# A change to a kernel

A Trainium2 kernel in Tile for eight cores. Each change is traced through the code before it is run; then its result is given, and at the end why.

## The inputs

From the reference program:

~~~python
D_MODEL = 1024
BATCH = 1
SEQ = 1024
DEPTH = 1
GRID_W = 64
CTX_LEN = 256
EPS = 1e-6
HY_WIDTH = D_MODEL // 2
HY_ORDER = 2
SHORT_CONV = 3
FILT_BANDS = 8
FILT_EMB = 1 + 2 * FILT_BANDS
FILT_HIDDEN = 64
DECAY_TARGET = 1e-2
FAST_DECAY_PCT = 0.3
SLOW_DECAY_PCT = 1.5
NA_HEADS = 8
NA_HEAD_DIM = 64
NA_WIDTH = NA_HEADS * NA_HEAD_DIM
NA_WIN_H = 8
NA_WIN_W = 16
NA_COL_BLOCK = 16
NA_COL_BAND = 32
N_EXPERTS = 16
EC_CAPACITY = 2
D_FF_EXPERT = 2816
COL_Q = 3 * HY_WIDTH
COL_K = COL_Q + NA_WIDTH
COL_V = COL_K + NA_WIDTH
COL_G_HY = COL_V + NA_WIDTH
COL_G_NA = COL_G_HY + D_MODEL
P_IN = COL_G_NA + D_MODEL
kernel_name = 'hybrid_hyena_natten_ec_dit_block'
~~~

The reference program's inputs, by name, type and shape, before any split over the cores:

~~~text
x: bfloat16 [1, 1024, 1024]
c: bfloat16 [1, 1024]
ctx: bfloat16 [1, 256, 1024]
c_ctx: bfloat16 [1024]
w_mod: bfloat16 [1, 1024, 6144]
b_mod: bfloat16 [1, 6144]
norm1_g: bfloat16 [1, 1024]
norm2_g: bfloat16 [1, 1024]
w_in: bfloat16 [1, 1024, 5120]
b_in: bfloat16 [1, 5120]
hy_short_w: bfloat16 [1, 3, 1536]
hy_short_b: bfloat16 [1, 1536]
hy_skip: bfloat16 [1, 2, 512]
filt_w1: bfloat16 [1, 17, 64]
filt_b1: bfloat16 [1, 64]
filt_w2: bfloat16 [1, 64, 64]
filt_b2: bfloat16 [1, 64]
filt_w3: bfloat16 [1, 64, 2048]
filt_freq: bfloat16 [1, 64]
na_rpb: bfloat16 [1, 8, 15, 31]
w_branch_hy: bfloat16 [1, 512, 1024]
w_branch_na: bfloat16 [1, 512, 1024]
w_out: bfloat16 [1, 1024, 1024]
w_router: bfloat16 [1, 1024, 16]
w_gate: bfloat16 [1, 16, 1024, 2816]
w_up: bfloat16 [1, 16, 1024, 2816]
w_down: bfloat16 [1, 16, 2816, 1024]
final_g: bfloat16 [1024]
~~~

## The kernel

This version passes the check below. Parts that the changes do not touch are left out, as marked.

~~~python
import math
from contextlib import ExitStack
import numpy as np
import ml_dtypes
import concourse.bass as bass
import concourse.tile as tile
from concourse import mybir
from concourse.kernels.custom_comms.mesh import (
    tile_mesh_allgather_device,
    tile_mesh_alltoall_device,
)
F32 = mybir.dt.float32
BF = mybir.dt.bfloat16
ACT = mybir.ActivationFunctionType
OP = mybir.AluOpType
AX = mybir.AxisListType
GROUPS = [list(range(8))]
L8 = ("core_a", "core_b", "hbm")
EPS = 1e-6
NEG = -1.0e30
def dbg(tc, name, ap):
    pass
def input_shard_spec():
    return {
        "w_mod": (None, None, L8),
        "b_mod": (None, L8),
        "hy_skip": (None, None, L8),
        "na_rpb": (None, L8, None, None),
        "w_gate": (None, L8, None, None),
        "w_up": (None, L8, None, None),
        "w_down": (None, L8, None, None),
    }
# ... lines 33 to 59 left out
def _ivm(s):
    return 16 + 2 * s + (2 if s > 3 else 0)
def _feats():
    L = 1024
    pos = np.arange(L, dtype=np.float64)
    t = pos / (L - 1)
    om = 2.0 * math.pi * pos / L
    bands = np.linspace(1e-4, 7, 8)
    ang = om[:, None] * bands[None]
    return np.concatenate([t[:, None], np.cos(ang), -np.sin(ang)], -1).T.astype(np.float32).copy()
def _deltas():
    mx = math.log(1e-2) / 0.3
    mn = math.log(1e-2) / 1.5
    d = -np.abs(np.linspace(mn, mx, 512)) / 1023.0
    return np.tile(d.reshape(8, 1, 64), (1, 128, 1)).astype(np.float32)
def _nat_consts():
    bf = ml_dtypes.bfloat16
    G = np.zeros((31, 127), np.float32)
# ... lines 78 to 90 left out
def kernel(tc, ins, outs):
# ... lines 92 to 105 left out
    iota_d = nc.inline_tensor(np.tile(np.arange(128), (128, 1)).astype(ml_dtypes.bfloat16), name="iota_tab")
# ... lines 107 to 114 left out
    def psum_phase(bufs):
        if "es" in ps_state:
            ps_state["es"].close()
        ps_state["es"] = ExitStack()
        ps_state["pool"] = ps_state["es"].enter_context(tc.psum_pool(name="psp", bufs=1))
        ps_state["bufs"] = bufs
    PS_WIDE = dict(mm=2, tp=2, na=1)
    PS_CONV = dict(mm=1, tp=1, na=2)
    cvp = es.enter_context(tc.psum_pool(name="cvp", bufs=1))
    psum_phase(PS_WIDE)
    def bank(tag, dt=F32):
        n = 2 if tag == "na" else 1
        pool, bufs = (cvp, 2) if tag == "cv" else (ps_state["pool"], ps_state["bufs"][tag])
        return pool.tile([128, (512 if dt == F32 else 1024) * n], dt, name=tag + "_ps", tag=tag, bufs=bufs)
    wg, wu, wd = ins["w_gate"], ins["w_up"], ins["w_down"]
    chunks, loads = {}, []
    FGS = [(4 * i, min(4, 22 - 4 * i)) for i in range(6)]
    order = []
    for e in range(2):
        for i in range(6):
            order += [(e, "g", i), (e, "u", i)]
        order += [(e, "d", i) for i in range(6)]
    wpools = {}
    SLOTS = ["A"] * 2 + ["B"] * 8 + ["C"] * 3
    SYNC = mybir.DependencyInfo(mybir.DependencyClass.Sync, mybir.DependencyReason.DATA)
    NOSYNC = mybir.DependencyInfo(mybir.DependencyClass.NoSync, mybir.DependencyReason.DATA)
    def load_next(after=()):
        i = len(loads)
        e, kind, fg = order[i]
        f0, nf = FGS[fg]
        t = wpools[SLOTS[i % 13]].tile([128, 4096], BF, name="wch", tag="wch")
        if kind == "d":
            v = t[:, 0 : 1024 * nf].rearrange("p (f n) -> p f n", f=nf)
            src = wd[0, e, 128 * f0 : 128 * (f0 + nf), :].rearrange("(f p) n -> p f n", p=128)
        else:
            v = t[:, 0 : 1024 * nf].rearrange("p (k n) -> p k n", k=8)
            src = (wg if kind == "g" else wu)[0, e, :, 128 * f0 : 128 * (f0 + nf)].rearrange("(k p) n -> p k n", p=128)
        ins_ = nc.sync.dma_start(out=v, in_=src)
        for a in after:
            tc.add_manual_dep(ins_.ins, a.ins.name, SYNC)
        loads.append(ins_)
        chunks[order[i]] = v
    id32 = keep.tile([128, 128], F32, name="id32")
    id16 = keep.tile([128, 128], BF, name="id16")
    cols = keep.tile([128, 51], F32, name="cols")
    modall = keep.tile([128, 8, 12], F32, name="modall")
    sc = keep.tile([128, 64], F32, name="sc")
    gT = keep.tile([128, 16, 128], F32, name="gT")
    wr = keep.tile([128, 8, 16], BF, name="wr")
    GWt = {}
    GWt["wrs"] = keep.tile([128, 8, 16], F32, name="wrs")
    GWt["lgB"] = keep.tile([128, 16], F32, name="lgB")
    triU = keep.tile([128, 128], F32, name="triU")
    io128 = keep.tile([128, 128], BF, name="io128")
    ones16 = keep.tile([128, 128], BF, name="ones16")
    mhalf = keep.tile([128, 1], F32, name="mhalf")
    zero16 = keep.tile([128, 128], BF, name="zero16")
    triB = keep.tile([128, 128], BF, name="triB")
# ... lines 173 to 180 left out
    xTo = T1.tile([128, 8, 128], BF, name="xTo")
    wloads = []
    N1, N2, FG, BG, BO, SW, SB = 0, 8, 16, 24, 40, 43, 49
    fbv = E2.tile([3, 2, 64], BF, name="fbv")
    for i, nm in enumerate(("filt_b1", "filt_b2", "filt_freq")):
        nc.gpsimd.dma_start(out=fbv[i : i + 1, 0, :], in_=ins[nm][:])
    nc.vector.tensor_copy(fbv[:, 1, :], fbv[:, 0, :])
    gt = pC.tile([31, 127], BF, name="gt")
    nc.gpsimd.dma_start(out=gt[:], in_=g_d[:])
    maskt = pC.tile([128, 64], BF, name="maskt")
    nc.gpsimd.dma_start(out=maskt[:], in_=mask_d[:])
    rpb = pC.tile([15, 31], BF, name="rpb")
    nc.gpsimd.dma_start(out=rpb[:], in_=ins["na_rpb"][0, 0])
    vecA = T1.tile([22, 128], BF, name="vecA")
    vecB = T1.tile([51, 128], BF, name="vecB")
    nc.gpsimd.memset(vecB[:], 0.0)
    rows = lambda t: t.rearrange("(k p) -> k p", p=128)
    drow = E2.tile([128, 64], F32, name="drow")
    nc.sync.dma_start(out=drow[:], in_=delt_d[bass.ds(pid, 1)].rearrange("a p o -> (a p) o"))
    tpos = E2.tile([128, 8], F32, name="tpos")
# ... lines 201 to 205 left out
    wmod = T1.tile([128, 8, 768], BF, name="wmod", tag="wm")
    nc.sync.dma_start(out=wmod[:], in_=ins["w_mod"][0].rearrange("(k p) n -> p k n", p=128))
    xt = T1.tile([128, 8, 1024], BF, name="xt", tag="t16")
# ... lines 209 to 213 left out
    featT = E2b.tile([17, 1024], F32, name="featT", tag="fe")
    fw1 = E2.tile([17, 64], BF, name="fw1")
    fw2 = E2.tile([128, 64], BF, name="fw2")
    fw3 = E2.tile([128, 4, 64], BF, name="fw3")
# ... lines 218 to 226 left out
    skrow = E2.tile([1, 128], BF, name="skrow")
# ... lines 228 to 248 left out
    wraw = T1a.tile([128, 8, 384], BF, name="wraw")
# ... lines 250 to 252 left out
    dfw = pC.tile([128, 16, 128], F32, name="dfw")
    nc.sync.dma_start(out=dfw[:], in_=dft_d[:, 0:16])
    ctxt = T1a.tile([128, 2, 1024], BF, name="ctxt", tag="ctxt")
# ... lines 256 to 263 left out
    with tc.high_priority():
        pv = bank("tp", BF)
        nc.tensor.transpose(pv[:, 0:22], vecA[:], id16[0:22, 0:22])
        colsA = T1.tile([128, 22], F32, name="colsA")
        nc.vector.tensor_copy(colsA[:], pv[:, 0:22])
        csig = T1.tile([128, 16], F32, name="csig")
        nc.scalar.activation(csig[:], colsA[:, 0:16], ACT.Tanh, scale=0.5)
        nc.vector.tensor_scalar(csig[:], csig[:], 0.5, 0.5, OP.mult, OP.add)
        nc.vector.tensor_mul(csig[:], csig[:], colsA[:, 0:16])
        csp = T1.tile([128, 8, 2, 2], BF, name="csp")
# ... lines 274 to 283 left out
        modown = T1.tile([128, 6, 2], F32, name="modown")
        modt = T1.tile([128, 6, 2, 2], F32, name="modt")
        nc.vector.tensor_copy(modt[:].rearrange("p a b c -> p (a b c)"), pm[:, 0:24])
        nc.vector.tensor_add(modown[:], modt[:, :, :, 0], modt[:, :, :, 1])
        mo_ = nc.vector.tensor_add(modown[:], modown[:], colsA[:, 16:22].unsqueeze(2).to_broadcast([128, 6, 2]))
    tile_mesh_allgather_device(
        tc, modall[:], modown[:].rearrange("p a b -> p (a b)"), "R p f -> S p R f", replica_groups=GROUPS
    )
    for ld in wloads:
        tc.add_manual_dep(ld.ins, mo_.ins.name, SYNC)
    mod = modall[:].rearrange("p r (a b) -> p (r a) b", b=2)
    def mcol(j, w=0):
        return mod[:, j, w : w + 1]
    dec = E2.tile([128, 8, 64], F32, name="dec")
    for b in range(8):
        nc.scalar.activation(dec[:, b], drow[:], ACT.Exp, scale=tpos[:, b : b + 1])
    fbc = E2.tile([128, 3], F32, name="fbc")
    pfb = bank("tp", BF)
    nc.tensor.transpose(pfb[:, 0:3], fbv[:].rearrange("a h n -> a (h n)"), id16[0:3, 0:3])
    nc.vector.tensor_copy(fbc[:], pfb[:, 0:3])
    fw1f = E2.tile([17, 64], F32, name="fw1f")
    nc.vector.tensor_copy(fw1f[:], fw1[:])
    fw2f = E2.tile([128, 64], F32, name="fw2f")
    nc.gpsimd.tensor_copy(fw2f[:], fw2[:])
    TWO_PI_HI = 6.28125
    TWO_PI_LO = 2 * math.pi - 6.28125
    MAGIC = 12582912.0
    def sin_layer(mms, bcol, name):
        h = E2.tile([128, 512], F32, name=name)
        ps = bank("mm")
        for g, (w, m) in enumerate(mms):
            nc.tensor.matmul(ps[64 * g : 64 * g + 64, :], w, m, start=True, stop=True)
        nc.vector.tensor_scalar(h[:], ps[:], fbc[:, bcol : bcol + 1], fbc[:, 2:3], OP.add, OP.mult)
        kk = E2.tile([128, 512], F32, name="kk", tag="kk")
# ... lines 318 to 326 left out
    xT = T1a.tile([128, 8, 1024], BF, name="xT")
    cT = T1a.tile([128, 8, 256], BF, name="cT")
    ssq = T1.tile([128, 10], F32, name="ssq")
    junk = T1.tile([128, 1024], BF, name="junk", tag="junk")
    def xsrc(b):
        return xt[:, b, :] if b < 8 else ctxt[:, b - 8, :]
    def xpose(b):
        ptt = bank("tp", BF)
        for k in range(8):
            nc.tensor.transpose(ptt[:, 128 * k : 128 * k + 128], xsrc(b)[:, 128 * k : 128 * k + 128], id16[:])
        dst = xT[:, :, 128 * b : 128 * b + 128] if b < 8 else cT[:, :, 128 * (b - 8) : 128 * (b - 8) + 128]
        (nc.vector.tensor_copy if b in (1, 4, 7) else nc.scalar.copy)(dst, ptt[:].rearrange("p (k t) -> p k t", k=8))
    def sumsq(b):
        nc.scalar.activation(junk[:], xsrc(b), ACT.Square, accum_out=ssq[:, b : b + 1])
    for b in range(8):
        xpose(b)
    h2h = E2.tile([128, 512], BF, name="h2h")
    h2l = E2.tile([128, 512], BF, name="h2l")
    nc.scalar.copy(h2h[:], h2f[:])
    nc.vector.tensor_sub(h2l[:], h2f[:], h2h[:])
    FU = E2.tile([128, 2, 8, 128], F32, name="FU")
    FUv = FU[:].rearrange("p a b (o n) -> p a b o n", o=2)
    for q in range(4):
        ps = bank("cv")
        for i in range(2):
            b = 2 * q + i
            g = 64 * (b // 4)
            for m, h_ in enumerate((h2h, h2l)):
                nc.tensor.matmul(
                    ps[:, 256 * i : 256 * i + 256], h_[g : g + 64, 128 * (b % 4) : 128 * (b % 4) + 128],
# ... lines 357 to 367 left out
    Fs = E2.tile([128, 8, 128], F32, name="Fs")
    fl3 = lambda t: t.rearrange("p b n -> p (b n)")
    nc.vector.tensor_add(Fs[:], FU[:, 0], FU[:, 1])
    nc.gpsimd.tensor_sub(FU[:, 0], FU[:, 0], FU[:, 1])
    pv = bank("na", BF)
    nc.tensor.transpose(pv[:, 0:51], vecB[:], id16[0:51, 0:51])
    nc.vector.tensor_copy(cols[:], pv[:, 0:51])
# ... lines 375 to 377 left out
    shp = T1.tile([128, 8, 2, 2], BF, name="shp")
    nc.vector.tensor_copy(shp[:, :, :, 0], mod[:, 0:8, :])
    nc.vector.tensor_sub(shp[:, :, :, 1], mod[:, 0:8, :], shp[:, :, :, 0])
    Whi = T1a.tile([128, 8, 384], BF, name="Whi")
    Wlo = T1a.tile([128, 8, 384], BF, name="Wlo")
    for k in range(8):
        nc.scalar.activation(Whi[:, k], wraw[:, k], ACT.Copy, scale=sc[:, k : k + 1])
        nc.vector.scalar_tensor_tensor(Wlo[:, k], wraw[:, k], sc[:, k : k + 1], Whi[:, k], OP.mult, OP.subtract)
    pz = bank("na")
    for g in range(3):
        for k in range(8):
# ... lines 389 to 392 left out
    zbt = T1.tile([128, 3, 2, 2], F32, name="zbt")
    nc.vector.tensor_copy(zbt[:].rearrange("p a b c -> p (a b c)"), pz[:, 0:12])
    zb = pC.tile([128, 3, 2], F32, name="zb")
    nc.vector.tensor_add(zb[:], zbt[:, :, :, 0], zbt[:, :, :, 1])
    nc.vector.tensor_add(zb[:], zb[:], cols[:, BO : BO + 3].unsqueeze(2).to_broadcast([128, 3, 2]))
    nzb = T1.tile([128, 3], F32, name="nzb")
    nc.vector.tensor_scalar(nzb[:], zb[:, :, 0], -1.0, None, OP.mult)
    swc = T1.tile([128, 2], F32, name="swc")
# ... lines 401 to 406 left out
    z3 = T1.tile([128, 3, 1026], F32, name="z3", tag="t16")
    zA, zB, zC = z3[:, 0], z3[:, 1], z3[:, 2]
    QQ = pC.tile([128, 1024], BF, name="QQ")
    KH = pC.tile([128, 1280], BF, name="KH")
    KL = pC.tile([128, 1280], BF, name="KL")
    vT_ = pC.tile([128, 1280], BF, name="vT_")
    uA = T1.tile([128, 1024], F32, name="uA", tag="wm")
    uB = T1.tile([64, 1024], F32, name="uB", tag="uB")
    vT = pC.tile([128, 8, 64], F32, name="vT")
    x1t = pC.tile([128, 8, 64], F32, name="x1t")
    x2t = pC.tile([128, 8, 64], F32, name="x2t")
    rr = T1.tile([128, 10], F32, name="rr")
    hbg = keep.tile([128, 16], F32, name="hbg")
    nc.vector.tensor_scalar(hbg[:], cols[:, BG : BG + 16], 0.5, None, OP.mult)
    rB = T1a.tile([128, 1280], F32, name="rB")
    def proj(g, hf, tag, ps=None):
        po = ps[:, 512 * hf : 512 * hf + 512] if ps is not None else None
        if ps is None:
            ps = bank(tag)
            po = ps[:]
        for i in range(16):
            k = i % 8
            w = (Whi if i < 8 else Wlo)[:, k, 128 * g : 128 * g + 128]
            nc.tensor.matmul(po, w, xT[:, k, 512 * hf : 512 * hf + 512], start=i == 0, stop=i == 15)
        return ps
    def zevac(ps, g, hf):
        o = 1 if g < 2 else 0
        sl = slice(o + 512 * hf, o + 512 * hf + 512)
        z = (zA, zB, zC)[g]
        nc.vector.tensor_mul(z[:, sl], ps, rB[:, 512 * hf : 512 * hf + 512])
    def shortconv(g, z, u, P):
        w0 = SW + 3 * g
        V = nc.vector
        V.tensor_copy(z[:, 0:1], nzb[:, g : g + 1])
        V.tensor_copy(z[:, 1025:1026], nzb[:, g : g + 1])
        nc.scalar.activation(
            u[:], z[0:P, 1:1025], ACT.Identity, bias=swc[0:P, g : g + 1], scale=cols[0:P, w0 + 1 : w0 + 2]
        )
        for d, o in ((0, 0), (2, 2)):
            w = cols[0:P, w0 + d : w0 + d + 1]
            V.scalar_tensor_tensor(u[:], z[0:P, o : o + 1024], w, u[:], OP.mult, OP.add)
    def row_stats(b0, b1, tag="na"):
        r_ = rr[:, b0:b1]
        nc.vector.tensor_scalar(r_, ssq[:, b0:b1], 1.0 / 1024, EPS, OP.mult, OP.add)
# ... lines 451 to 470 left out
        ps = bank("mm")
# ... lines 472 to 477 left out
    for hf in range(2):
        zevac(proj(2, hf, "tp")[:], 2, hf)
    for b in (8, 9):
        xpose(b)
        sumsq(b)
    row_stats(8, 10, "tp")
    Wc = T1a.tile([128, 8, 2, 128], BF, name="Wc", tag="ctxt")
    ct_ = T1.tile([128, 256], F32, name="ct_")
    wct = T1.tile([128, 8, 128], F32, name="wct", tag="hxf")
# ... lines 487 to 494 left out
    def stage1_even(U, A, B, A0, A8, tmp):
        V = nc.vector
# ... lines 497 to 512 left out
    def stage1_odd(U, A, B, tmp, t2):
        V = nc.vector
        p2, m2 = tmp[:, 2], tmp[:, 6]
        X = t2[:, 0:4]
# ... lines 517 to 522 left out
        E = t2[:, 8:16]
# ... lines 524 to 535 left out
    KR = pC.tile([128, 8, 2, 128], F32, name="KR")
    KW = pC.tile([128, 8, 128], F32, name="KW")
    ftmp = E2b.tile([128, 12, 128], F32, name="ftmp", tag="ftmp")
    ft2w = E2b.tile([128, 18, 128], F32, name="ft2", tag="ft2")
    ft2 = ft2w[:, 0:16]
    for part, U in ((0, Fs[:]), (1, FU[:, 0])):
        fe = E2b.tile([128, 2, 4, 128], F32, name="fe", tag="fe")
        fo = E2b.tile([128, 2, 4, 128], F32, name="fo", tag="fo")
# ... lines 544 to 576 left out
    zq = T1.tile([128, 1], F32, name="zq")
    kf = T1.tile([128, 1280], F32, name="kf", tag="wm")
# ... lines 579 to 590 left out
    div = E2b.tile([128, 18, 128], F32, name="div", tag="ft2")
# ... lines 592 to 594 left out
    qf = T1.tile([128, 1024], F32, name="qf", tag="uB")
    ql = T1.tile([128, 1024], BF, name="ql", tag="junk")
    bc8 = lambda t: t.unsqueeze(2).to_broadcast([128, 8, 128])
    G = nc.gpsimd
    hxf = T1.tile([128, 8, 128], F32, name="hxf", tag="hxf")
    def f_hxf():
        G.tensor_mul(hxf[:], xTo[:], rBo[:].unsqueeze(1).to_broadcast([128, 8, 128]))
        G.tensor_mul(hxf[:], hxf[:], bc8(sc[:, 0:8]))
        G.tensor_add(hxf[:], hxf[:], bc8(mod[:, 0:8, 0]))
    def f_hx():
        hxh = NAp.tile([128, 8, 128], BF, name="hxh")
        hxl = NAp.tile([128, 8, 128], BF, name="hxl")
        st["hx"] = (hxh, hxl)
        nc.scalar.copy(hxh[:], hxf[:])
        G.tensor_sub(hxl[:], hxf[:], hxh[:])
    def f_x2():
        shortconv(1, zB, uB, 64)
        ps = bank("mm")
        for b in range(8):
            nc.tensor.transpose(ps[:, 64 * b : 64 * b + 64], uB[:, 128 * b : 128 * b + 128], id32[0:64, 0:64])
        nc.scalar.copy(x2t[:], ps[:].rearrange("p (b n) -> p b n", b=8))
    def f_q():
        nc.scalar.activation(qf[hs], zB[hs, 1:1025], ACT.Identity, bias=zq[hs], scale=0.125)
        nc.scalar.copy(QQ[hs], qf[hs])
        nc.gpsimd.tensor_sub(ql[hs], qf[hs], QQ[hs])
        nc.sync.dma_start(out=QQ[lw], in_=ql[hs])
    def f_gate(q):
        def f():
# ... lines 623 to 633 left out
            for i in range(4):
                j = 4 * q + i
                nc.scalar.activation(
                    gT[:, j], ps[:, 128 * i : 128 * i + 128], ACT.Tanh, bias=hbg[:, j : j + 1], scale=0.5
                )
            nc.gpsimd.tensor_scalar(gT[:, 4 * q : 4 * q + 4], gT[:, 4 * q : 4 * q + 4], 0.5, 0.5, OP.mult, OP.add)
        return f
    def f_vtk():
        ps = bank("tp", BF)
        for b in range(10):
            nc.tensor.transpose(
                ps[:, 64 * b : 64 * b + 64], vT_[hs, 128 * b : 128 * b + 128], id16[hs, 64:128]
            )
        nc.vector.tensor_copy(vtk[:], ps[:, 0:512].rearrange("p (b n) -> p b n", b=8))
        nc.vector.tensor_copy(vck[:], ps[:, 512:640].rearrange("p (b n) -> p b n", b=2))
    def f_gw():
        T2c_s.close()
        E2b_s.close()
        T1_s.close()
        wpools["A"] = es.enter_context(tc.sbuf_pool(name="wA", bufs=2))
        GW = G_s.enter_context(tc.sbuf_pool(name="GW", bufs=1))
        for nm in ("RCh", "RCn"):
            GWt[nm] = GW.tile([128, 8, 128], BF, name=nm)
        for nm in ("WH", "WN", "WO"):
            GWt[nm] = GW.tile([128, 8, 1024], BF, name=nm)
        GWt["mf"] = GW.tile([128, 8, 128], F32, name="mf")
        GWt["mt"] = GW.tile([128, 4, 128], F32, name="mt")
        GWt["mh"] = GW.tile([128, 8, 128], BF, name="mh")
        GWt["ml"] = GW.tile([128, 8, 128], BF, name="ml")
        GWt["xo"] = GW.tile([128, 1024], BF, name="xo")
# ... lines 664 to 670 left out
    def hl_send(src, rc, tg):
        snd = NAp.tile([128, 8, 128], BF, name="snd_" + tg, tag="snd")
        hl = NAp.tile([128, 8, 2, 64], BF, name="hl_" + tg, tag="hl")
        nc.scalar.copy(hl[:, :, 0, :], src[:])
        nc.vector.tensor_sub(hl[:, :, 1, :], src[:], hl[:, :, 0, :])
        pt_ = bank("cv" if tg == "h" else "tp", BF)
        for b in range(8):
            nc.tensor.transpose(pt_[:, 128 * b : 128 * b + 128], hl[:, b].rearrange("p a n -> p (a n)"), id16[:])
        nc.vector.tensor_copy(snd[:], pt_[:].rearrange("p (b t) -> p b t", b=8))
        if tg == "h":
            f_gw()
        tile_mesh_alltoall_device(tc, GWt[rc][:], snd[:], replica_groups=GROUPS)
    def f_merge(W_, rc, q, tag):
        ps = bank(tag)
        for i in range(4):
            j = 4 * q + i
            for R in range(8):
                nc.tensor.matmul(
                    ps[:, 128 * i : 128 * i + 128], GWt[W_][:, R, 128 * j : 128 * j + 128],
                    GWt[rc][:, R], start=R == 0, stop=R == 7,
                )
        return ps[:].rearrange("p (i t) -> p i t", i=4)
    def f_ma(q):
        def f():
            sl = slice(4 * q, 4 * q + 4)
            nc.vector.tensor_mul(GWt["mf"][:, sl], f_merge("WH", "RCh", q, "cv"), gT[:, sl])
        return f
    G_s = ExitStack()
    st = {}
    def f_na_a(b):
        def f():
# ... lines 702 to 706 left out
            Tf = Tt[:].rearrange("p j k -> p (j k)")[:, 64 * j0 : 64 * j0 + nk]
            pss = bank("na")
            qs = slice(128 * b, 128 * b + 128)
            for lo_, hi_, k0 in ((0, 512, 64 * kr0), (512, nk, 64 * kr0 + 512), (nk, nk + 256, 1024)):
# ... lines 711 to 718 left out
            mx = NAp.tile([128, 1], F32, name="mx", tag="mx", bufs=2)
            nc.vector.reduce_max(mx[:], pss[:, 0 : nk + 256], AX.X, negate=True)
            Pm = NAp.tile([128, 832], BF, name="Pm", tag="Pm", bufs=2)
            sm = NAp.tile([128, 1], F32, name="sm", tag="sm", bufs=2)
# ... lines 723 to 725 left out
    def f_na_b(b):
        def f():
# ... lines 728 to 734 left out
            for i in range(2):
                segs.append((nk + 128 * i, 128, vck[:, i, :]))
            ptp = bank("tp", BF)
            for i, (s0, n, _) in enumerate(segs):
                nc.tensor.transpose(ptp[0:n, 128 * i : 128 * i + 128], Pm[:, s0 : s0 + n], id16[:])
            PT = NAp.tile([128, 7, 128], BF, name="PT", tag="PT", bufs=2)
            if interior:
# ... lines 742 to 747 left out
            po_ = bank("cv")[:, 0:64]
            for i, (s0, n, vv) in enumerate(segs):
                nc.tensor.matmul(po_, PT[0:n, i, :], vv, start=i == 0, stop=i == len(segs) - 1)
            nc.scalar.activation(nat[:, b, :], po_, ACT.Copy, scale=sm[:, 0:1])
        return f
    def long_conv(U, o, mulT, Y):
        V = nc.vector
        tmp = T2.tile([128, 12, 64], F32, name="ctmp", tag="ctmp")
        t2 = T2.tile([128, 16, 64], F32, name="ct2", tag="ct2")
        TR = [T2.tile([128, 4, 3, 64], F32, name="TR%d" % g, tag="TR%d" % g) for g in range(2)]
        YT = E2b.tile([128, 2, 4, 3, 64], F32, name="YT", tag="ftmp")
        YT = [YT[:, g] for g in range(2)]
        ZZ = E2b.tile([128, 2, 4, 2, 64], F32, name="ZZ", tag="fo")
        ZZ = [ZZ[:, g] for g in range(2)]
# ... lines 762 to 782 left out
        def pointwise(g, P):
            T = T2.tile([128, 2, 4, 2, 64], F32, name="pwt", tag="pwt")
            V.tensor_mul(T[:, 0], P, KR[:, 4 * g : 4 * g + 4, :, ko])
            V.tensor_mul(T[:, 1], P, KW[:, 4 * g : 4 * g + 4, ko].unsqueeze(2).to_broadcast([128, 4, 2, 64]))
            V.tensor_sub(YT[g][:, :, 0], T[:, 0, :, 0], T[:, 1, :, 1])
            V.tensor_add(YT[g][:, :, 1], T[:, 1, :, 0], T[:, 0, :, 1])
            V.tensor_scalar(YT[g][:, :, 2], YT[g][:, :, 0], -1.0, None, OP.mult)
# ... lines 790 to 816 left out
        cw = T2.tile([128, 16, 64], F32, name="cw", tag="ct2")
# ... lines 818 to 824 left out
        q8 = E2b.tile([128, 16, 64], F32, name="q8", tag="fe")
# ... lines 826 to 833 left out
        S_p = T2.tile([128, 2, 2, 64], F32, name="S_p", tag="S_p")
        S_m = T2.tile([128, 2, 2, 64], F32, name="S_m", tag="S_m")
# ... lines 836 to 868 left out
    y1 = T2.tile([128, 8, 64], F32, name="y1")
    y2 = T2.tile([128, 8, 64], F32, name="y2")
    for _ in long_conv(vT, 0, x1t, y1):
        pass
    pB = bank("na")
    for hf in range(2):
        proj(1, hf, None, pB)
        zevac(pB[:, 512 * hf : 512 * hf + 512], 1, hf)
    f_q()
    rpT = pC.tile([31, 16], BF, name="rpT")
    TB0 = pC.tile([128, 16, 64], BF, name="T0")
    TB1 = pC.tile([128, 16, 64], BF, name="T1")
    vtk = pC.tile([128, 8, 64], BF, name="vtk")
    vck = pC.tile([128, 2, 64], BF, name="vck")
    def f_tb():
        prp = bank("tp", BF)
        nc.tensor.transpose(prp[0:31, 0:15], rpb[:], id16[0:15, 0:15])
        nc.vector.memset(rpT[:], 0.0)
        nc.scalar.copy(rpT[:, 0:15], prp[0:31, 0:15])
        nc.gpsimd.memset(TB0[:], 0.0)
        for half in range(2):
            ps = bank("tp")
            nc.tensor.matmul(
                ps[0:64, :], id16[:, 0:64], maskt[:, 32 * half : 32 * half + 32].unsqueeze(2).to_broadcast([128, 32, 16]),
# ... lines 893 to 906 left out
    vrow = T1.tile([32, 128], F32, name="vrow")
    vcol = T1.tile([128, 4, 8], F32, name="vcol")
    for i, c_ in enumerate((mod[:, 16:24, 0], sc[:, 16:24], mod[:, 24:32, 0], mod[:, 40:48, 0])):
        nc.gpsimd.tensor_copy(vcol[:, i], c_)
    ps = bank("tp")
    nc.tensor.transpose(ps[0:32, 0:128], vcol[:].rearrange("p a b -> p (a b)"), id32[:])
    nc.scalar.copy(vrow[:], ps[0:32, 0:128])
    drp = es.enter_context(tc.tile_pool(name="drp", bufs=1, space=bass.MemoryType.DRAM))
    drow_ = drp.tile([4, 1024], F32, name="drow_")
    nc.gpsimd.dma_start(out=drow_[:].rearrange("v (k p) -> (v k) p", p=128), in_=vrow[:])
    for i, nm in enumerate(("g1B", "s2B", "shB")):
        GWt[nm] = rowsP.tile([128, 1024], F32, name=nm, tag=nm)
# ... lines 919 to 923 left out
    for _ in cv2:
        pass
    nc.vector.tensor_copy(xTo[:], xT[:, :, bass.ds(pid_v * 128, 128)])
    rBo = T1.tile([128, 128], F32, name="rBo")
# ... lines 928 to 933 left out
    nat = NAp.tile([128, 8, 64], F32, name="nat")
    wgt = NAp.tile([128, 8, 2048], BF, name="wgt")
    def ld_wgt(h):
        nc.sync.dma_start(
            out=wgt[:, :, 1024 * h : 1024 * h + 1024],
            in_=w_in[0, :, 3072 + 1024 * h : 4096 + 1024 * h].rearrange("(k p) n -> p k n", p=128),
        )
# ... lines 941 to 958 left out
    ps = bank("mm")
# ... lines 960 to 974 left out
    h2all = keepB.tile([128, 8, 1024], BF, name="h2all")
    x1k = keepB.tile([128, 1024], F32, name="x1k")
    wpools["B"] = es.enter_context(tc.sbuf_pool(name="wB", bufs=8, side="right"))
    for i in range(6):
        load_next([loads[-2]])
    mf, mt, mh, ml = (GWt[n] for n in ("mf", "mt", "mh", "ml"))
    T3_s = ExitStack()
    T3 = T3_s.enter_context(tc.sbuf_pool(name="T3", bufs=1))
    for q in range(2):
        sl = slice(4 * q, 4 * q + 4)
        nc.vector.tensor_mul(mt[:], f_merge("WN", "RCn", q, "mm"), gT[:, 8 + 4 * q : 12 + 4 * q])
        nc.vector.tensor_add(mf[:, sl], mf[:, sl], mt[:])
        last = nc.scalar.copy(mh[:, sl], mf[:, sl])
        nc.vector.tensor_sub(ml[:, sl], mf[:, sl], mh[:, sl])
    dbg(tc, "mf", mf)
    x1T = T3.tile([128, 8, 128], F32, name="x1T")
    lst = T3.tile([128, 4], F32, name="lst")
    plg = bank("na")
    h2tok = keepB.tile([128, 1024], BF, name="h2tok")
    h2f_ = GWt["mf"][:].rearrange("p a b -> p (a b)")
    junk = T3.tile([128, 512], F32, name="junk2")
    pso = [bank(t) for t in ("cv", "cv", "tp")]
    WOP = [(0, 512), (512, 256), (768, 256)]
    terms = [(m, t_, k) for q in range(2) for m, t_ in ((0, mh), (1, ml)) for k in range(4 * q, 4 * q + 4)]
    def wo_mm(i, part):
        c0, w = WOP[i]
        for m, t_, k in terms[8 * part : 8 * part + 8]:
            nc.tensor.matmul(
                pso[i][:, 0:w], t_[:, k], GWt["WO"][:, k, c0 : c0 + w],
                start=(m, k) == (0, 0), stop=(m, k) == (1, 7),
            )
    def wo_res(i):
        c0, w = WOP[i]
        hs_ = slice(c0, c0 + w)
        nc.vector.tensor_mul(x1k[:, hs_], pso[i][:, 0:w], GWt["g1B"][:, hs_])
        nc.vector.tensor_add(x1k[:, hs_], x1k[:, hs_], GWt["xo"][:, hs_])
        nc.scalar.activation(junk[:, 0:w], x1k[:, hs_], ACT.Square, accum_out=lst[:, i : i + 1])
        nc.gpsimd.tensor_mul(h2f_[:, hs_], x1k[:, hs_], GWt["s2B"][:, hs_])
    def wo_log(i):
        c0, w = WOP[i]
        n, k0 = w // 128, c0 // 128
        ps = bank("mm")
        for j in range(n):
            k = k0 + j
            nc.tensor.transpose(ps[:, 128 * j : 128 * j + 128], x1k[:, 128 * k : 128 * k + 128], id32[:])
        nc.vector.tensor_copy(x1T[:, k0 : k0 + n], ps[:, 0:w].rearrange("p (i t) -> p i t", i=n))
        for k in range(k0, k0 + n):
            nc.tensor.matmul(plg[:, 0:16], x1T[:, k], GWt["wrs"][:, k], start=k == 0, stop=k == 7)
    wo_mm(0, 0)
    wo_mm(0, 1)
    wo_res(0)
    wo_mm(1, 0)
    wo_mm(1, 1)
    wo_res(1)
    wo_mm(2, 0)
    wo_log(0)
    wo_mm(2, 1)
    wo_res(2)
    wo_log(1)
    wo_log(2)
    dbg(tc, "x1T", x1T)
    def rms_cols(ss, r):
        for i in range(1, ss.shape[1]):
            nc.vector.tensor_add(r, ss[:, 0:1] if i == 1 else r, ss[:, i : i + 1])
        nc.vector.tensor_scalar(r, r, 1.0 / 1024, EPS, OP.mult, OP.add)
        nc.gpsimd.tensor_tensor(r, r, mhalf[:], OP.pow)
    r2 = lst[:, 3:4]
    rms_cols(lst[:, 0:3], r2)
    affr = keep.tile([128, 8, 2], F32, name="affr")
    aff = T3.tile([128, 8, 2], F32, name="aff")
    affv = aff[:].rearrange("p a b -> p (a b)")
    lmx = T3.tile([128, 1], F32, name="lmx")
    lsm = T3.tile([128, 1], F32, name="lsm")
    nc.vector.scalar_tensor_tensor(affv, plg[:, 0:16], r2, GWt["lgB"][:], OP.mult, OP.add)
    nc.vector.reduce_max(lmx[:], affv, AX.X, negate=True)
    nc.scalar.activation(affv, affv, ACT.Exp, bias=lmx[:, 0:1], accum_out=lsm[:])
    nc.vector.reciprocal(lsm[:], lsm[:])
    fin = nc.vector.tensor_scalar(affv, affv, lsm[:, 0:1], None, OP.mult)
    dbg(tc, "aff", aff)
    tile_mesh_alltoall_device(tc, affr[:], aff[:], replica_groups=GROUPS)
    h2i = nc.vector.scalar_tensor_tensor(h2tok[:], h2f_, r2, GWt["shB"][:], OP.mult, OP.add)
    tc.add_manual_dep(h2i.ins, fin.ins.name, NOSYNC)
    tile_mesh_allgather_device(tc, h2all[:], h2tok[:], "R p f -> S p R f", replica_groups=GROUPS)
    T3_s.close()
    G_s.close()
    wpools["C"] = es.enter_context(tc.sbuf_pool(name="wC", bufs=3))
    post = es.enter_context(tc.sbuf_pool(name="post", bufs=1))
    aB = post.tile([128, 2, 1024], F32, name="aB", tag="p8")
    def bcast(e):
        ps = bank("na") if e else None
        for q in range(2):
            pq = ps[:, 512 * q : 512 * q + 512] if e else bank("mm")[:]
            for i in range(4):
                t_ = nc.tensor.transpose(
                    pq[:, 128 * i : 128 * i + 128], affr[:, 4 * q + i, e : e + 1].to_broadcast([128, 128]), id32[:]
                )
            nc.scalar.copy(aB[:, e, 512 * q : 512 * q + 512], pq)
        return t_
    with tc.high_priority():
        got_aff = bcast(0)
    for i in range(len(order) - len(loads)):
        load_next([got_aff] if i < 1 else [loads[-2]])
    affh = post.tile([128, 8, 2, 2], BF, name="affh")
    ST = post.tile([128, 2, 1024], BF, name="ST")
    g2B = rowsP.tile([128, 1024], F32, name="g2B", tag="g1B")
    fgB = rowsP.tile([128, 1024], BF, name="fgB", tag="s2B")
    nc.gpsimd.dma_start(out=g2B[:], in_=drow_[3:4, :].to_broadcast([128, 1024]))
    nc.gpsimd.dma_start(out=fgB[:], in_=ins["final_g"][:].unsqueeze(0).to_broadcast([128, 1024]))
    gsl = post.tile([128, 2], F32, name="gsl")
    xeT = [post.tile([128, 8, 128], BF, name="xe%d" % e) for e in range(2)]
    SSt = [post.tile([128, 8, 128], BF, name="SS%d" % e, tag="SS%d" % e) for e in range(2)]
    def rank(e):
        cnt = bank("cv")
        te = post.tile([128, 8, 128], BF, name="te", tag="te")
        for b in range(8):
            nc.gpsimd.tensor_scalar(te[:, b], aB[:, e, 128 * b : 128 * b + 128], affr[:, b, e : e + 1], None, OP.is_equal)
        nc.gpsimd.tensor_mul(te[:], te[:], triB[:].unsqueeze(1).to_broadcast([128, 8, 128]))
        nc.tensor.matmul(cnt[:, 0:8], zero16[:], ones16[:, 0:8], start=True, stop=False)
        for b in range(8):
            s_ = affr[:, b, e : e + 1]
            cm = post.tile([128, 1024], BF, name="cm", tag="cm", bufs=3)
            n = 128 * b + 128
            nc.vector.tensor_scalar(cm[:, 0:n], aB[:, e, 0:n], s_, None, OP.is_lt)
            if b < 7:
                nc.vector.tensor_scalar(cm[:, n:1024], aB[:, e, n:], s_, None, OP.is_le)
            for c in range(8):
                nc.tensor.matmul(cnt[:, c : c + 1], cm[:, 128 * c : 128 * c + 128], ones16[:, 0:1], start=False, stop=False)
        for b in range(8):
            nc.tensor.matmul(cnt[:, b : b + 1], te[:, b], ones16[:, 0:1], start=False, stop=b == 7)
        rk = post.tile([128, 8], F32, name="rk", tag="rk", bufs=2)
        nc.vector.tensor_copy(rk[:], cnt[:, 0:8])
        for b in range(8):
            nc.vector.tensor_scalar(SSt[e][:, b], io128[:], rk[:, b : b + 1], None, OP.is_equal)
    def slots(e):
        ps = bank("tp", BF)
        for b in range(8):
            nc.tensor.transpose(ps[:, 128 * b : 128 * b + 128], SSt[e][:, b], id16[:])
        nc.vector.tensor_copy(ST[:, e], ps[:])
    def gather(e):
        SS = SSt[e]
        for q in range(2):
            ps = bank("mm")
            for i in range(4):
                k = 4 * q + i
                for b in range(8):
                    nc.tensor.matmul(
                        ps[:, 128 * i : 128 * i + 128], h2all[:, b, 128 * k : 128 * k + 128], SS[:, b],
                        start=b == 0, stop=b == 7,
                    )
            nc.scalar.copy(xeT[e][:, 4 * q : 4 * q + 4], ps[:].rearrange("p (i n) -> p i n", i=4))
        pg = bank("tp")
        for b in range(8):
            nc.tensor.matmul(pg[:, 0:2], SS[:, b], affh[:, b, e], start=b == 0, stop=b == 7)
        gs2 = post.tile([128, 2], F32, name="gs2", tag="gs2")
        nc.vector.tensor_copy(gs2[:], pg[:, 0:2])
        nc.vector.tensor_add(gsl[:, e : e + 1], gs2[:, 0:1], gs2[:, 1:2])
    nc.vector.tensor_copy(affh[:, :, :, 0], affr[:])
    nc.vector.tensor_sub(affh[:, :, :, 1], affr[:], affh[:, :, :, 0])
    with tc.high_priority():
        rank(0)
        gather(0)
    bcast(1)
    rank(1)
    slots(0)
    dbg(tc, "ST", ST)
    hT = [post.tile([128, 22, 128], BF, name="hT", tag="hT") for e in range(2)]
    yS = rowsP.tile([128, 2, 1024], BF, name="yS", tag="shB")
    def gate_up(e, i):
        f0, nf = FGS[i]
        pgt, put = bank("mm"), bank("cv")
        for kind, ps in (("g", pgt), ("u", put)):
            w = chunks[(e, kind, i)]
            for f in range(nf):
                for k in range(8):
                    nc.tensor.matmul(
                        ps[:, 128 * f : 128 * f + 128], w[:, k, 128 * f : 128 * f + 128], xeT[e][:, k],
                        start=k == 0, stop=k == 7,
                    )
        gsb = post.tile([128, 512], F32, name="gsb", tag="gsb", bufs=2)
        nc.scalar.activation(gsb[:, 0 : 128 * nf], pgt[:, 0 : 128 * nf], ACT.Silu)
        nc.vector.tensor_mul(
            hT[e][:, f0 : f0 + nf].rearrange("p f t -> p (f t)"), gsb[:, 0 : 128 * nf], put[:, 0 : 128 * nf]
        )
    def down(e, i, dhs, pd):
        f0, nf = FGS[i]
        w = chunks[(e, "d", i)]
        for f in range(nf):
            for dh in dhs:
                nc.tensor.matmul(
                    pd[:, 512 * dh : 512 * dh + 512], hT[e][:, f0 + f], w[:, f, 512 * dh : 512 * dh + 512],
                    start=f0 + f == 0, stop=f0 + f == 21,
                )
    def yscale(e, dh, pd):
        hs_ = slice(512 * dh, 512 * dh + 512)
        nc.vector.scalar_tensor_tensor(yS[:, e, hs_], pd[:, hs_], gsl[:, e : e + 1], g2B[:, hs_], OP.mult, OP.mult)
    for i in range(6):
        gate_up(0, i)
    gather(1)
    slots(1)
    pd0 = bank("na")
    for i in range(6):
        down(0, i, (0, 1), pd0)
    for dh in range(2):
        yscale(0, dh, pd0)
    for i in range(6):
        gate_up(1, i)
    pd1 = bank("na")
    h2v = h2all[:].rearrange("p a b -> p (a b)")
    COL = [(0, 512), (512, 256), (768, 256)]
    PT2 = [h2v[:, 8 * c0 : 8 * (c0 + w)].rearrange("p (s n) -> p s n", s=8) for c0, w in COL]
    RC2 = [
        post.tile([128, 8, w], BF, name="RC2_%d" % i, **({"tag": "p8"} if i == 0 else {}))
        for i, (c0, w) in enumerate(COL)
    ]
    lst2 = post.tile([128, 4], F32, name="lst2")
    xf = rowsP.tile([128, 1024], F32, name="xf", tag="g1B")
    jk2 = post.tile([128, 512], F32, name="jk2", tag="gsb", bufs=2)
    ztok = post.tile([128, 1024], BF, name="ztok")
    zw = [wpools["C"].tile([128, 4096], BF, name="zw", tag="wch") for _ in range(2)]
    zv = [zw[0][:], zw[1][:, 0:2048], zw[1][:, 2048:4096]]
    zall = [v.rearrange("p (r n) -> p r n", r=8) for v in zv]
    rall = post.tile([128, 8, 1], F32, name="rall")
    ov = out[0].rearrange("(r p) d -> p r d", p=128)
    def down_cols(i, fis):
        c0, w = COL[i]
        for fi in fis:
            f0, nf = FGS[fi]
            for f in range(nf):
                nc.tensor.matmul(
                    pd1[:, c0 : c0 + w], hT[1][:, f0 + f], chunks[(1, "d", fi)][:, f, c0 : c0 + w],
                    start=f0 + f == 0, stop=f0 + f == 21,
                )
        if 5 not in fis:
            return
        cs = slice(c0, c0 + w)
        nc.vector.scalar_tensor_tensor(yS[:, 1, cs], pd1[:, cs], gsl[:, 1:2], g2B[:, cs], OP.mult, OP.mult)
    def combine(i):
        c0, w = COL[i]
        n = 512 // w
        for g in range(0, 8, n):
            ps = bank(("mm", "cv")[g // n % 2])
            for j in range(n):
                for e in range(2):
                    nc.tensor.matmul(
                        ps[:, w * j : w * j + w], ST[:, e, 128 * (g + j) : 128 * (g + j) + 128],
                        yS[:, e, c0 : c0 + w], start=e == 0, stop=e == 1,
                    )
            (nc.scalar.copy if g // n % 2 else nc.vector.tensor_copy)(
                PT2[i][:, g : g + n], ps[:].rearrange("p (j n) -> p j n", j=n)
            )
        tile_mesh_alltoall_device(tc, RC2[i][:], PT2[i], replica_groups=GROUPS)
    def own_sum(i):
        c0, w = COL[i]
        cs = slice(c0, c0 + w)
        ps = bank("tp")
        for R in range(8):
            nc.tensor.matmul(ps[:, 0:w], id16[:], RC2[i][:, R], start=R == 0, stop=R == 7)
        nc.vector.tensor_add(xf[:, cs], ps[:, 0:w], x1k[:, cs])
        nc.scalar.activation(jk2[:, 0:w], xf[:, cs], ACT.Square, accum_out=lst2[:, i : i + 1])
        nc.vector.tensor_mul(ztok[:, cs], xf[:, cs], fgB[:, cs])
        tile_mesh_allgather_device(tc, zall[i], ztok[:, cs], "R p f -> S p R f", replica_groups=GROUPS)
    down_cols(0, range(4))
    down_cols(1, range(4))
    down_cols(0, (4, 5))
    down_cols(1, (4, 5))
    combine(0)
    down_cols(2, range(6))
    combine(1)
    combine(2)
    for i in range(3):
        own_sum(i)
    r3 = lst2[:, 3:4]
    rms_cols(lst2[:, 0:3], r3)
    tile_mesh_allgather_device(tc, rall[:], r3, "R p f -> S p R f", replica_groups=GROUPS)
    for r in range(8):
        for i, (c0, w) in enumerate(COL):
            dst = h2all[:, r, c0 : c0 + w]
            if r % 3 == 2:
                nc.scalar.activation(dst, zall[i][:, r], ACT.Copy, scale=rall[:, r])
            else:
                nc.vector.tensor_scalar(dst, zall[i][:, r], rall[:, r], None, OP.mult)
        nc.sync.dma_start(out=ov[:, r], in_=h2all[:, r])
    ps_state["es"].close()
    es.close()
~~~

## The check

Each version is built for the chip and then run in the instruction-level simulator with its race detector on. The run must end, and the outputs must be finite and agree with the reference within bounds. A version can fail by a data race, a semaphore race, a deadlock, NaN or inf, wrong values, a read of memory that it has not written, or a refusal by the build. The simulator fills memory that was never written with NaN and refuses most reads of bytes that still belong to an earlier tile. Tile gives a tile its slot at its first write; tiles of one tag take their slots in the order in which the code first writes them, while other ready work may be reordered; a deadlock over slots is found when the kernel is built.

## Change 1, to the kernel above

~~~diff
--- before.py
+++ after.py
@@ -1178,7 +1178,6 @@
         yscale(0, dh, pd0)
     for i in range(6):
         gate_up(1, i)
-    pd1 = bank("na")
     h2v = h2all[:].rearrange("p a b -> p (a b)")
     COL = [(0, 512), (512, 256), (768, 256)]
     PT2 = [h2v[:, 8 * c0 : 8 * (c0 + w)].rearrange("p (s n) -> p s n", s=8) for c0, w in COL]
@@ -1189,11 +1188,12 @@
     lst2 = post.tile([128, 4], F32, name="lst2")
     xf = rowsP.tile([128, 1024], F32, name="xf", tag="g1B")
     jk2 = post.tile([128, 512], F32, name="jk2", tag="gsb", bufs=2)
-    ztok = post.tile([128, 1024], BF, name="ztok")
-    zw = [wpools["C"].tile([128, 4096], BF, name="zw", tag="wch") for _ in range(2)]
-    zv = [zw[0][:], zw[1][:, 0:2048], zw[1][:, 2048:4096]]
-    zall = [v.rearrange("p (r n) -> p r n", r=8) for v in zv]
-    rall = post.tile([128, 8, 1], F32, name="rall")
+    ztok = post.tile([128, 512], BF, name="ztok")
+    ztok1 = post.tile([128, 514], BF, name="ztok1")
+    zw = wpools["C"].tile([128, 4096], BF, name="zw", tag="wch")
+    zall0 = zw[:].rearrange("p (r n) -> p r n", r=8)
+    zall1 = post.tile([128, 8, 514], BF, name="zall1")
+    pdt = [bank("tp")[:], bank("tp")[:, 0:256], bank("na")[:, 0:256]]
     ov = out[0].rearrange("(r p) d -> p r d", p=128)
     def down_cols(i, fis):
         c0, w = COL[i]
@@ -1201,17 +1201,17 @@
             f0, nf = FGS[fi]
             for f in range(nf):
                 nc.tensor.matmul(
-                    pd1[:, c0 : c0 + w], hT[1][:, f0 + f], chunks[(1, "d", fi)][:, f, c0 : c0 + w],
+                    pdt[i], hT[1][:, f0 + f], chunks[(1, "d", fi)][:, f, c0 : c0 + w],
                     start=f0 + f == 0, stop=f0 + f == 21,
                 )
         if 5 not in fis:
             return
         cs = slice(c0, c0 + w)
-        nc.vector.scalar_tensor_tensor(yS[:, 1, cs], pd1[:, cs], gsl[:, 1:2], g2B[:, cs], OP.mult, OP.mult)
-    def combine(i):
+        nc.vector.scalar_tensor_tensor(yS[:, 1, cs], pdt[i], gsl[:, 1:2], g2B[:, cs], OP.mult, OP.mult)
+    def combine(i, s0=0, s1=8):
         c0, w = COL[i]
         n = 512 // w
-        for g in range(0, 8, n):
+        for g in range(s0, s1, n):
             ps = bank(("mm", "cv")[g // n % 2])
             for j in range(n):
                 for e in range(2):
@@ -1222,17 +1222,18 @@
             (nc.scalar.copy if g // n % 2 else nc.vector.tensor_copy)(
                 PT2[i][:, g : g + n], ps[:].rearrange("p (j n) -> p j n", j=n)
             )
-        tile_mesh_alltoall_device(tc, RC2[i][:], PT2[i], replica_groups=GROUPS)
+        if s1 == 8:
+            tile_mesh_alltoall_device(tc, RC2[i][:], PT2[i], replica_groups=GROUPS)
     def own_sum(i):
         c0, w = COL[i]
         cs = slice(c0, c0 + w)
-        ps = bank("tp")
+        ps = bank("na")
         for R in range(8):
             nc.tensor.matmul(ps[:, 0:w], id16[:], RC2[i][:, R], start=R == 0, stop=R == 7)
         nc.vector.tensor_add(xf[:, cs], ps[:, 0:w], x1k[:, cs])
         nc.scalar.activation(jk2[:, 0:w], xf[:, cs], ACT.Square, accum_out=lst2[:, i : i + 1])
-        nc.vector.tensor_mul(ztok[:, cs], xf[:, cs], fgB[:, cs])
-        tile_mesh_allgather_device(tc, zall[i], ztok[:, cs], "R p f -> S p R f", replica_groups=GROUPS)
+        z = ztok1[:, c0 - 512 : c0 - 512 + w] if i else ztok[:]
+        nc.vector.tensor_mul(z, xf[:, cs], fgB[:, cs])
     down_cols(0, range(4))
     down_cols(1, range(4))
     down_cols(0, (4, 5))
@@ -1240,19 +1241,22 @@
     combine(0)
     down_cols(2, range(6))
     combine(1)
-    combine(2)
-    for i in range(3):
-        own_sum(i)
-    r3 = lst2[:, 3:4]
-    rms_cols(lst2[:, 0:3], r3)
-    tile_mesh_allgather_device(tc, rall[:], r3, "R p f -> S p R f", replica_groups=GROUPS)
+    combine(2, 0, 4)
+    own_sum(0)
+    combine(2, 4, 8)
+    tile_mesh_allgather_device(tc, zall0, ztok[:], "R p f -> S p R f", replica_groups=GROUPS)
+    own_sum(1)
+    own_sum(2)
+    rms_cols(lst2[:, 0:3], ztok1[:, 512:514].bitcast(F32))
+    tile_mesh_allgather_device(tc, zall1[:], ztok1[:], "R p f -> S p R f", replica_groups=GROUPS)
     for r in range(8):
-        for i, (c0, w) in enumerate(COL):
-            dst = h2all[:, r, c0 : c0 + w]
+        r3 = zall1[:, r, 512:514].bitcast(F32)
+        for c0, z in ((0, zall0), (512, zall1)):
+            dst = h2all[:, r, c0 : c0 + 512]
             if r % 3 == 2:
-                nc.scalar.activation(dst, zall[i][:, r], ACT.Copy, scale=rall[:, r])
+                nc.scalar.activation(dst, z[:, r, 0:512], ACT.Copy, scale=r3)
             else:
-                nc.vector.tensor_scalar(dst, zall[i][:, r], rall[:, r], None, OP.mult)
+                nc.vector.tensor_scalar(dst, z[:, r, 0:512], r3, None, OP.mult)
         nc.sync.dma_start(out=ov[:, r], in_=h2all[:, r])
     ps_state["es"].close()
     es.close()
~~~

### Trace

1. The hunks, in order.
 - `pd1 = bank("na")` is removed.
 - `ztok` shrinks to `[128, 512]`. `ztok1` `[128, 514]`, `zall1` `[128, 8, 514]` and `pdt` (two "tp" tiles, one "na" tile) are new. `zw` becomes one "wch" tile of pool wC, and `rall` goes.
 - `down_cols` accumulates into `pdt[i]`.
 - `combine` gets `s0, s1` and sends only when `s1 == 8`.
 - `own_sum` takes "na" instead of "tp", writes `ztok` or a slice of `ztok1`, and no longer gathers.
 - The tail reorders the calls, puts the row scale into `ztok1[:, 512:514]` as one fp32, gathers twice and reads the scale from `zall1`.

2. PSUM shapes. `bank("tp")[:]` is 512 fp32, one full bank. `bank("tp")[:, 0:256]` is half a bank, and `bank("na")[:, 0:256]` lies in the first bank of a two-bank tile. The matmul widths are 512, 256 and 256, so each output stays in one bank. Before, columns 512:768 and 768:1024 shared the second bank of `pd1`. Now each of the three groups has its own bank.

3. Does interleaving the groups lose partial sums? Issue order is `down_cols(0, range(4))`, `down_cols(1, range(4))`, `down_cols(0, (4, 5))`, `down_cols(1, (4, 5))`. The start flag is on `f0 + f == 0`, at the first trip of fi=0. Stop is at 21, where fi=5 has f0=20, nf=2. The Trainium skill says a first matmul clears the written bits of its whole 2 KiB bank on the quadrants it writes. `pdt[0]` and `pdt[1]` are separate live tiles in different banks, so neither start clears the other.

4. Slots of "tp". `pdt[0]` is live until the `yS` product after fi=5, while `pdt[1]` is first written before that. PS_WIDE gives tp=2 and PS_CONV gives tp=1; the phase call that is last before this point is in lines left out. With two slots both are granted, the earlier user being `slots(1)`, whose `ST` copy ends it. With one slot, `down_cols(0, (4, 5))` needs only `pdt[0]`, `hT[1]` and chunks, so it is ready work that may go ahead and free the slot. No printed line makes a cycle.

5. Slots of "na". The order of first writes is `pd0`, `pdt[2]`, then three `own_sum` tiles. `pd0` ends with `yscale(0, 1, pd0)`. `pdt[2]` is written by `down_cols(2, range(6))` and read by its `yS` product, before `own_sum(0)` in the code. `own_sum(0)` needs `RC2[0]`, which depends on `combine(0)` and not on a later "na" tile. `own_sum(1)` waits only for the add of `own_sum(0)`. Even one slot suffices.

6. `combine(2, 0, 4)`: n = 512 // 256 = 2, g = 0, 2. `combine(2, 4, 8)`: g = 4, 6. The bank choice `g // n % 2` gives mm, cv, mm, cv as before. All eight blocks of `PT2[2]` are written before the one exchange, which is issued at s1 = 8. `combine(0)` and `combine(1)` use the defaults and do send.

7. Slot of `zw`. Pool C holds loads 10, 11, 12, 23, 24, 25, then `zw`, which follows load 23 in the rotation. Load 23 is order index 18 + 5, `(1, "u", 2)`, last read in `gate_up(1, 2)`, ahead of the first gather. `zall0` is `[128, 8, 512]`, 4096 elements, the full tile.

8. Is every byte of `ztok1` written before it is sent? `own_sum(1)` has c0=512, w=256 and writes 0:256. `own_sum(2)` has c0=768 and writes 256:512. `rms_cols` writes 512:514 through the fp32 view. All three precede the gather of `ztok1[:]` in the code and write the same tile, so Tile has the dependencies. `lst2[:, 0:3]` is complete, since all three `accum_out` writes come earlier.

9. Operand legality of the fp32 view. Its byte offset in `ztok1` is 1024. In `zall1` row r it is 1028·r + 1024: 1024 at r=0, 5136 at r=4, 8220 at r=7. All are multiples of 4, and the row of 8224 bytes ends exactly at 8220 + 4. The Trainium skill asks for a start at a multiple of the element size, which holds. `rms_cols` uses VectorE adds and a GpSimd pow, all in SBUF. `r3` is `[128, 1]` fp32, as `rall[:, r]` was.

10. The fp32 scale travels as two bf16 elements. A plain DMA with equal types copies bytes, so the value arrives exactly. The low half can have the bit pattern of a bf16 NaN: about one in 256 values, some four of 1024 tokens. No engine reads those two columns as bf16: `z[:, r, 0:512]` stops before them. A finite check on the DMA itself, by dtype, would object; nothing printed shows one. This stays a risk, not a finding.

11. SBUF. The growth in `post` is -2048 - 32 + 1024 + 1056 (1028 padded) + 8224 = 8224 bytes. `post` printed: aB 8192, affh 64, ST 4096, gsl 32, xe 4096, SS 4096, te 2048, cm 6144, rk 64, gs2 32, hT 5632, gsb 4096, RC2_1 and RC2_2 8192, lst2 32, ztok 1024, ztok1 1056, zall1 8224; sum 57120.
 wA 16384, wB 65536 and wC 24576 make 106496. keepB: 16384 + 4096 + 2048 = 22528. rowsP: 12288. Printed keep tiles: 12352.
 The total is 210784, against the 208 KiB (212992) the Trainium skill gives as usable. About 2,000 bytes stay free. Pools or tiles in left-out lines could alter this, but no printed line exceeds it.

12. Final loop. `dst` is `h2all[:, r, c0 : c0 + 512]` for c0 = 0 and 512, covering 1024 columns. These bytes alias `PT2`, which the three exchanges read. The exchanges come earlier in the code on the same tile, so the overwrite waits for them. At r = 0 and 1 VectorE scales, at r = 2 ScalarE, at r = 7 VectorE. The output DMA reads after both halves.

13. Removed waits. Dropping the `rall` gather removes the only separate source of the scale, and each reader now depends on the `zall1` gather. `ztok` is sent after `own_sum(0)` alone, and no later call writes `ztok`, because i=1, 2 go to `ztok1`. `jk2`, reused by the three squares, is ordered as one tile on ScalarE.

14. Weighing. No step reaches a failure. The riskiest new access is the bitcast scale, closed by the aligned `512:514` slices and the `0:512` limit on the bf16 reads. Behind it come the SBUF margin of about 2,000 bytes and a possible NaN test on the packed halves. The forecast is a pass, with space and the packed pattern as the main doubts.

Verdict before the run: it passes the check (chance of passing: 69 in 100).

### Result

The version produced NaN or inf.

~~~text
concourse.bass_interp.WorkerFailure: Worker process crashed during simulation: 5 (exit code 1), 6 (exit code 1)
Worker 5 raised bass_rust.NonfiniteError: ztok1_3475 has 1 nan elements, 0.0015199416342412452%
(The other workers' errors are in this exception's `raised`, and on stderr.)
~~~

## Trying a fix

Step 10 named this fault: one NaN in `ztok1` is 1/(128·514) = 0.00152 %, a half of the scale packed in `512:514`, read as bf16 by the gather. The repair needs a finite carrier: as fp32 words, each bf16 pair takes its finite upper half's exponent.

~~~diff
--- before.py
+++ after.py
@@ -1190,8 +1190,8 @@
     jk2 = post.tile([128, 512], F32, name="jk2", tag="gsb", bufs=2)
     ztok = post.tile([128, 512], BF, name="ztok")
-    ztok1 = post.tile([128, 514], BF, name="ztok1")
+    ztok1 = post.tile([128, 257], F32, name="ztok1")
     zw = wpools["C"].tile([128, 4096], BF, name="zw", tag="wch")
     zall0 = zw[:].rearrange("p (r n) -> p r n", r=8)
-    zall1 = post.tile([128, 8, 514], BF, name="zall1")
+    zall1 = post.tile([128, 8, 257], F32, name="zall1")
     pdt = [bank("tp")[:], bank("tp")[:, 0:256], bank("na")[:, 0:256]]
     ov = out[0].rearrange("(r p) d -> p r d", p=128)
@@ -1233,5 +1233,5 @@
         nc.vector.tensor_add(xf[:, cs], ps[:, 0:w], x1k[:, cs])
         nc.scalar.activation(jk2[:, 0:w], xf[:, cs], ACT.Square, accum_out=lst2[:, i : i + 1])
-        z = ztok1[:, c0 - 512 : c0 - 512 + w] if i else ztok[:]
+        z = ztok1[:, (c0 - 512) // 2 : (c0 - 512 + w) // 2].bitcast(BF) if i else ztok[:]
         nc.vector.tensor_mul(z, xf[:, cs], fgB[:, cs])
     down_cols(0, range(4))
@@ -1248,14 +1248,14 @@
     own_sum(1)
     own_sum(2)
-    rms_cols(lst2[:, 0:3], ztok1[:, 512:514].bitcast(F32))
+    rms_cols(lst2[:, 0:3], ztok1[:, 256:257])
     tile_mesh_allgather_device(tc, zall1[:], ztok1[:], "R p f -> S p R f", replica_groups=GROUPS)
     for r in range(8):
-        r3 = zall1[:, r, 512:514].bitcast(F32)
-        for c0, z in ((0, zall0), (512, zall1)):
+        r3 = zall1[:, r, 256:257]
+        for c0, z in ((0, zall0[:, r]), (512, zall1[:, r, 0:256].bitcast(BF))):
             dst = h2all[:, r, c0 : c0 + 512]
             if r % 3 == 2:
-                nc.scalar.activation(dst, z[:, r, 0:512], ACT.Copy, scale=r3)
+                nc.scalar.activation(dst, z, ACT.Copy, scale=r3)
             else:
-                nc.vector.tensor_scalar(dst, z[:, r, 0:512], r3, None, OP.mult)
+                nc.vector.tensor_scalar(dst, z, r3, None, OP.mult)
         nc.sync.dma_start(out=ov[:, r], in_=h2all[:, r])
     ps_state["es"].close()
~~~

The gather now reads 257 fp32 words per partition. Words 0:256 hold finite bf16 pairs and word 256 the finite scale, so neither view shows a NaN. Sizes stay 1028 and 8224 bytes, and every slice is word-aligned. The new risk is the narrowing bitcast from fp32 to bf16, used as an output and as an input. The final loop and both gathers' ordering may still hide a fault, since the run stopped before them. Chance of passing: 86 in 100.

The patched version passed the check.

The run confirms that with fp32 words as carrier no NaN is reported; the patched version was not run on a chip. The same bytes travel, so the patch only quiets the check, and gives up nothing of the change. "read as bf16 by the gather" is not shown: the message names no instruction. "since the run stopped before them" is unsupported for the gathers: that of `ztok[:]` precedes `rms_cols` in the code, and the message may come from that of `ztok1[:]`.

## Why change 1 failed

The message shows that a finite test reads the tile in a 16-bit type, whatever the halves mean. The low half of an fp32 value holds mantissa bits, which can take any pattern. Before the change the scale travelled as fp32 through its own gather into `rall`, and the bf16 tile `ztok` carried ordinary products. Neither run separates the declared dtype from that of the access, or a test at the write from one at the gather's read.

On a chip only the checker objects: the Trainium skill makes a DMA with equal dtypes a plain copy, and the readers take the bits as fp32 through `zall1[:, r, 512:514].bitcast(F32)` while `z[:, r, 0:512]` skips them (not run).

The trace in hindsight. Step 10 found the cause, with the right rate: "The low half can have the bit pattern of a bf16 NaN: about one in 256 values, some four of 1024 tokens." It then set it aside because "nothing printed shows" a finite check, and step 14 ranked it behind the SBUF margin. That assumed the simulator tests only what engines compute with. Step 14 is false where it calls the scale "closed by the aligned `512:514` slices and the `0:512` limit on the bf16 reads": both concern the engines, and the gather of `ztok1[:]` still names columns 512:514 in bf16.

The check lists "NaN or inf" as a failure and does not limit it to the outputs. With about four expected hits, the chance that no row is hit is near two percent, so the doubt turned on one question about the checker alone.

The space sum of step 11 recounts correctly at 210784 bytes, and the patched version keeps the sizes of both tiles. Steps 2, 3, 5 and 7 hold; step 4 names only `slots(1)` as the earlier user of "tp" and omits `pg` of `gather(1)`, which ends at its `gs2` copy.

To carry over. When a change packs raw fp32 bits into a bf16 tile through `bitcast`, count how many 16-bit halves can be NaN or inf patterns and treat every read of them through a bf16 view, a DMA's included, as subject to the simulator's finite check, even where every engine reads those bits as fp32.
